# A change to a kernel

A Trainium2 kernel in raw Bass. Each change is traced through the code before it is run; then its result is given, and at the end why.

## The inputs

From the reference program:

~~~python
D_MODEL = 1024
BATCH = 1
SEQ = 256
DEPTH = 2
MEM_LEN = 256
HEAD_DIM = 64
SELF_WIDTH = 3 * D_MODEL // 4
N_MOBA_HEADS = SELF_WIDTH // HEAD_DIM
N_DIFF_HEADS = SELF_WIDTH // (2 * HEAD_DIM)
N_MEM_HEADS = 4
MEM_WIDTH = N_MEM_HEADS * HEAD_DIM
A_IN = 3 * SELF_WIDTH + MEM_WIDTH
B_IN = SELF_WIDTH + MEM_WIDTH
D_FF = 4 * D_MODEL
MOBA_BLOCK = 256
MOBA_TOPK = 3
Q_BLOCK = 128
MOBA_Q_CHUNK = 32
ROPE_THETA = 10000.0
EPS = 1e-6
NEG = -1e30
N_A_LAYERS = DEPTH // 2
N_B_LAYERS = DEPTH - N_A_LAYERS
DEPTH_2 = 1
CHUNK = 64
MIX_WIDTH = D_MODEL
A_WIDTH = MIX_WIDTH // 2
B_WIDTH = MIX_WIDTH - A_WIDTH
A_HEADS = A_WIDTH // HEAD_DIM
B_HEADS = B_WIDTH // HEAD_DIM
KV_LATENT = 128
IDX_HEADS = 4
IDX_DIM = 32
TOPK_MAX = 256
NUM_BUCKETS = 32
MAX_DISTANCE = 128
ROPE_BASE = 10000.0
RMS_EPS = 1e-6
GN_EPS = 1e-5
FFN_HIDDEN = ((-(-(8 * D_MODEL) // 3) + 255) // 256) * 256
IN_WIDTH = sum(IN_SIZES)
IN_OFFSETS = [int(o) for o in np.cumsum(IN_SIZES)[:-1]]
def setup_inputs(seed=0):
    out = dict(first_inputs(seed))
    for name, value in second_inputs(seed + 1).items():
        if name != "x":
            out[name + "_2"] = value
    return out
def setup_inputs(seed=0):
    import zlib
    import numpy as np
    out = dict(_drawn_inputs(seed))
    spreads = {}
    factors = {'a_lambda': 3.282,
     'a_mem_norm': 8.0,
     'kv_norm': 4.868,
     'b_norm_attn': 8.0,
     'b_mem_norm': 8.0,
     'q_norm_w_2': 8.0,
     'k_norm_w_2': 8.0,
     'kv_norm_w_2': 6.984,
     'rel_bias_2': 5.981,
     'ret_gn_w_2': 7.887,
     'ret_gn_b_2': 6.938,
     'norm2_w_2': 4.229}
    for name, (base, spread) in spreads.items():
        noise = np.random.default_rng([zlib.crc32(name.encode()), seed]).standard_normal(out[name].shape)
        drawn = base * np.exp(spread * noise) if base else spread * noise
        out[name] = __import__('jax').numpy.asarray(drawn.astype(out[name].dtype))
    for name, factor in factors.items():
        out[name] = (out[name] * factor).astype(out[name].dtype)
    return out
~~~

## The kernel

This version passes the check below. Parts that the changes do not touch are left out, as marked.

~~~python
from contextlib import ExitStack
import math
import numpy as np
import concourse.bass as bass
from concourse import mybir
F32 = mybir.dt.float32
F32R = mybir.dt.float32r
BF16 = mybir.dt.bfloat16
I32 = mybir.dt.int32
ACT = mybir.ActivationFunctionType
ALU = mybir.AluOpType
AX_X = mybir.AxisListType.X
P = 128
TOK = 256
NT = TOK // P
D = 1024
KT = D // P
DH = 64
COLS = 512
UK = 4
RING = 4
FRING = 3
AHEAD = 3
SELF = 768
DFF = 4096
CHUNKS = DFF // COLS
FFN = 2816
FCHUNK = 256
FCHUNKS = FFN // FCHUNK
# ... lines 30 to 44 left out
SMALL = 292
MOVES = {}
GAINS = ["a_mem_norm", "b_mem_norm", "a_norm_attn", "a_norm_mlp", "kv_norm", "b_norm_attn",
# ... lines 48 to 54 stand in the diff
    a = np.arange(half, dtype=np.float32)
    ten = np.float32(10000.0)
    out = {}
# ... lines 58 to 74 left out
def build(nc, A, out):
    UNITS = []
    def unit(w, rows, cols, nk=UK, gain=None):
# ... lines 78 to 83 left out
        else:
            at, parts = 0, []
# ... lines 86 to 89 left out
        un.n, un.nk, un.parts, un.gain = n, nk, parts, gain
        UNITS.append(un)
        return len(UNITS) - 1
    def chunk_units(w, cols, gain=None):
        return [unit(w, h * UK * P, cols, gain=None if gain is None else GAINS.index(gain) * KT + UK * h)
                for h in range(2)]
    STEPS = []
    count = Step()
    count.t, count.hi, count.chunk, count.s, count.o, count.resid = 0, 0, 0, 0, 0, 0
    count.rstd, count.rope, count.exp, count.relu2, count.osq, count.ss = 0, 0, 0, 0, 0, 0
    count.decayed, count.w, count.dots, count.rope_read = 0, 0, 0, 0
    count.up, count.inverse, count.sums = 0, 0, 0
    free = {}
    kinds = {}
    def add(kind):
        st = Step()
        kinds[kind] = kinds.get(kind, -1) + 1
        st.kind, st.name = kind, f"{kind} {kinds[kind]}"
        STEPS.append(st)
        return st
    def program(engine):
        steps = list(STEPS)
        at = {st.name: st for st in STEPS}
# ... lines 113 to 117 left out
    with ctx:
        def sb(name, shape, dt=F32):
            return ctx.enter_context(nc.sbuf_tensor(name, shape, dt))
        def sem(name):
            return ctx.enter_context(nc.semaphore(name))
# ... lines 123 to 127 left out
        set_hi, set_lo = ([s[:, :, part, :] for s in sets] for part in range(2))
        o_nat = sb("o_nat", [P, NT, D])
        zq = sb("zq", [P, 2, NT, COLS])
# ... lines 131 to 134 left out
        wT = sb("wT", [P, 2, COLS])
        memkv = sb("memkv", [P, 2, COLS])
        rope1 = sb("rope1_sb", [P, NT, 4 * 32])
        rope2 = sb("rope2_sb", [P, NT, 4 * 32])
        ident = sb("ident", [P, P])
# ... lines 140 to 147 left out
        selmask = sb("selmask", [P, NT, TOK], BF16)
        stat = sb("stat", [P, STATS])
        newton = sb("newton", [P, 2, 16])
        newton_dve = sb("newton_dve", [P, 2, 16])
        minus_half = sb("minus_half", [P, 16])
# ... lines 153 to 159 stand in the diff
        relu_dots = wT[:, :, :].rearrange("p a b -> p (a b)").rearrange("p (h n) -> p h n", h=4)
        score = [o_nat[:, 0, SMALL + 4:SMALL + 4 + P], e[:, 1, COLS - TOK:COLS]]
        work = wT[:, 1, COLS - TOK:COLS]
        btoep = [memkv[:, :, :].rearrange("p a b -> p (a b)").rearrange("p (h n) -> p h n", h=4),
                 set_lo[1][:, 0:4, :].bitcast(F32)]
        fgb = qk[:, 16:20, :].rearrange("p a b -> p (a b)")
        gn = zq[:, 0, :, :]
# ... lines 167 to 172 stand in the diff
        biasvec = e[0:8, 1, :]
        grow = [qk[0:len(group) * KT, 23 - i, 0:P] for i, group in enumerate((GAINS[:FIRST], GAINS[FIRST:]))]
        ncol = [0]
# ... lines 176 to 179 left out
        pb = lambda n: ctx.enter_context(nc.psum_tensor(n, [P, 2, COLS], F32))
        Pp, Tp, Sp, Op = pb("proj"), pb("turn"), pb("score"), pb("outp")
        Pb, Tb, Sb, Ob = ([pair[:, i, :] for i in range(2)] for pair in (Pp, Tp, Sp, Op))
# ... lines 183 to 192 left out
        mul_done = sem("mul_done")
        t_full = sem("t_full")
        t_hi = sem("t_hi")
        t_evac = [sem(f"t_evac{i}") for i in range(2)]
# ... lines 197 to 203 left out
        o_full = sem("o_full")
        osq_done = sem("osq_done")
        o_evac = sem("o_evac")
        resid_done = sem("resid_done")
        ss_done = sem("ss_done")
        rstd_done = sem("rstd_done")
        up_copied = sem("up_copied")
        up_added = sem("up_added")
# ... lines 212 to 218 stand in the diff
        sel_done = sem("sel_done")
        kava_done = sem("kava_done")
        ka_done = sem("ka_done")
# ... lines 222 to 249 left out
        def turned(n):
            return t_evac[n % 2], n // 2 + 1
        def t_use():
            n = count.t
            count.t += 1
            return n
        def turn_operand(src, half, gains, ready, set_free, cols=None):
            use = [t_use(), t_use()]
            for b in range(2):
                st = add("turn_operand")
                st.src, st.half, st.gains, st.ready, st.set_free = src, half, gains, ready, set_free
                st.b, st.use, st.hi = b, use, count.hi
            count.hi += 2
            return use
        split_next = [0]
        def split(u):
            while split_next[0] <= u:
                st = add("split")
                st.u = split_next[0]
                split_next[0] += 1
        def multiply(u, lhs, k0, use, bank, start, stop, hold=False, tiles=range(NT)):
            st = add("multiply")
            st.u, st.lhs, st.k0, st.use, st.bank, st.start = u, lhs, k0, use, bank, start
            st.stop, st.freed, st.tiles = stop, [free[bank, t] for t in range(NT)] if start else None, tiles
            if not hold:
                split(u + AHEAD)
        def multiply_around(action, *a):
            multiply(*a, hold=True, tiles=[0])
            done = action()
            multiply(*a, hold=True, tiles=[1])
            return done
        def half_around(action, us, h, lhs, use, bank="P"):
# ... lines 282 to 284 left out
        def evacuate(u, pieces, scale, slot_free=None, silu=False, bank="P"):
# ... lines 286 to 292 left out
        def rope_chunk(u, slot, table, scale, slot_free, bank="P"):
# ... lines 294 to 315 left out
        tok = lambda t: slice(t * P, (t + 1) * P)
        def pairs(a, first, n, scale=1.0):
# ... lines 318 to 336 left out
        ITEMS = []
# ... lines 338 to 378 left out
        def inverse_use(st, summed=True):
# ... lines 380 to 393 left out
        def statistics(src, ready, factor=None, kind="plain"):
            first, st = add("square_sum"), add("statistics")
            st.src, st.ready, st.n, st.ss, st.rs = src, ready, count.rstd, col(2), col(2)
            first.st = st
            st.what, st.factor = kind, factor
            if kind == "final":
                st.ss2, st.r2 = col(2), col(2)
            st.sums = count.ss + 1
            count.ss += 3 if kind == "final" else 2
            count.rstd += 2 if kind == "final" else 1
            st.n_done = count.rstd
            return st
        g_at = lambda name: GAINS.index(name) * KT
# ... lines 407 to 418 left out
        def mul_chunk_half(us, h, lhs, uses, bank="P", mixed=()):
# ... lines 420 to 467 left out
        multiply(v0[0], 0, 0, x1[0], "P", True, False, hold=True, tiles=[0])
# ... lines 469 to 471 left out
        multiply(v0[0], 0, 0, x1[0], "P", True, False, hold=True, tiles=[1])
# ... lines 473 to 486 left out
        r1 = rope_chunk(qk1[1], 1, rope1, rs_x, zfree[1])
# ... lines 488 to 500 left out
            multiply(memB[h], 1, UK * h, m1[h], "P", h == 0, h == 1, hold=True, tiles=[t])
# ... lines 502 to 553 left out
        (uses_a, r), mkB = finish_attention(A["a_w_out"][0], d[8:12], o8, memB[1], 1, g_at("a_norm_mlp"), vneed,
                                            memory_keys)
        zfree[1] = mkB + 1
        def mlp_units(w_up, w_down):
            base = len(UNITS)
            up = lambda j: [unit(w_up, h * UK * P, [(j * COLS, COLS)]) for h in range(2)]
            down = lambda j: [unit(w_down, j * COLS, [(c * COLS, COLS)]) for c in range(2)]
            up(0)
            for j in range(CHUNKS - 1):
                up(j + 1)
# ... lines 564 to 571 stand in the diff
                st.freed = [[free[b, t] for t in range(NT)] for b in "OS"]
            up_first(base, 0, [0], use0)
# ... lines 574 to 581 stand in the diff
            st.freed = [free["P", t] for t in range(NT)]
            st.w = (w_up, w_down)
            split_next[0] += 4 * (CHUNKS - 1)
            count.up += 2 * CHUNKS
            for t in range(NT):
                free["P", t] = (up_added, count.up - 1)
            return stt, base
        def mlp_end(base, gain, scale):
            ul = base + 4 * CHUNKS - 2
            mlp_step = STEPS[-1]
            uset, xset = mlp_step.uset, mlp_step.hset
# ... lines 593 to 599 left out
        sc, base = mlp(A["a_w_up"][0], A["a_w_down"][0], 0, uses_a, r, g_at("a_norm_mlp"))
        a0, r1, last = mlp_end(base, None, sc)
# ... lines 602 to 604 left out
        k0 = chunk_units(wkv, [(0, 512)], "kv_norm")
# ... lines 606 to 622 left out
        mul_chunk_half(k0, 1, 0, xb, mixed=(m[0], m[1]))
# ... lines 624 to 661 left out
        (uses_a, r), _ = finish_attention(A["b_w_out"][0], c[8:12], o8, last, 1, g_at("b_norm_mlp"), v_all,
                                          lambda: None)
        st = add("late_loads")
        st.o = count.o
        sc, base = mlp(A["b_w_up"][0], A["b_w_down"][0], 0, uses_a, r, g_at("b_norm_mlp"))
        a0, r1, last = mlp_end(base, g_at("norm1_w_2"), sc)
        w = A["w_in_2"][0]
        at = 512 + SMALL
# ... lines 670 to 685 left out
        small.chunk, small.ss, small.rs = ev.chunk, col(2), col(2)
# ... lines 687 to 728 left out
            multiply(us[h], 0, UK * h, use[h], "P", h == 0, h == 1, hold=True, tiles=[t])
# ... lines 730 to 733 left out
        kava.use, kava.s, kava.ss, kava.rs = sn_use, s_use((kava_done, 1)), col(2), col(2)
# ... lines 735 to 770 left out
        qn.chunk, qn.ss, qn.rs = ev.chunk, col(16), col(16)
        split(qa[1] + AHEAD)
        last = retention_out(3)
        group = add("group_center")
        group.o, group.mu, group.va, group.rs = last[1], col(16), col(16), col(16)
# ... lines 776 to 783 left out
        st = add("gain_load")
        st.free = zfree[0]
# ... lines 786 to 801 left out
        multiply(ua, 1, UK, o2, "P", True, False, hold=True, tiles=[0])
# ... lines 803 to 805 left out
        multiply(ua, 1, UK, o2, "P", True, False, hold=True, tiles=[1])
# ... lines 807 to 816 left out
        uses_a, r = out_tail(ub, (uc, 1, 0, o1), (ud, 1, 0, o1), 0, g_at("norm2_w_2"))
        fbase = len(UNITS)
        gate_up = lambda j: [unit_gate(j, h) for h in range(2)]
# ... lines 820 to 828 left out
        def unit_fdown(j):
            return unit(A["w_down_2"][0], j * FCHUNK, [(0, D)], nk=2)
        gate_up(0)
        for j in range(FCHUNKS - 1):
# ... lines 833 to 849 stand in the diff
        slot, prev, fills = [], [], []
        owner, filled = [None] * RING, [0] * RING
        for u in range(N_UNITS):
            s = u % RING if u < fbase else (fbase + (u - fbase) % FRING) % RING
# ... lines 854 to 871 left out
        def _(sp):
            def load(u):
# ... lines 874 to 877 left out
                for src, ks, cs in UNITS[u].parts:
                    sp.dma_start(dst[:, ks, cs], src).then_inc(landed[slot[u]], 16)
            def load_half(u, i):
                src, ks, cs = UNITS[u].parts[i]
# ... lines 882 to 913 left out
            def load_constants():
                load_gains(sp, 1)
                def spread(dst, src):
# ... lines 917 to 955 left out
            last = STEPS[-1]
# ... lines 957 to 962 left out
        def _(pool):
# ... lines 964 to 980 left out
            for st in program("POOL"):
# ... lines 982 to 1006 left out
                elif st.kind == "statistics":
# ... lines 1008 to 1012 left out
                    ins.then_inc(rstd_done, 1)
                    if st.what == "final":
                        pool.wait_ge(ss_done, st.sums + 2)
                        behind(inverse_rms(st.r2, st.ss2, D))
                        pool.tensor_tensor(st.rs, st.rs, st.r2, ALU.mult).then_inc(rstd_done, 1)
                elif st.kind == "diff_norm":
                    pool.wait_ge(osq_done, st.items[1].osq)
                    inverse_rms(st.ors, st.oss, P).then_inc(inverse_done, 1)
                elif st.kind == "small_norm":
# ... lines 1022 to 1027 stand in the diff
                    pool.wait_ge(gn_landed, 32)
                    behind(pool.tensor_tensor(y, y, gn[:, 0, :], ALU.mult))
                    behind(pool.tensor_tensor(y, y, gn[:, 1, :], ALU.add))
                    pool.wait_ge(*st.st.gate)
                    pool.tensor_tensor(y, y, zq[:, 1, 0, :], ALU.mult).then_inc(ob_done, 1)
        @block.scalar
        def _(act):
            def split_hi(u):
# ... lines 1036 to 1043 left out
                if prev[u] is not None:
                    act.wait_ge(mul_done, 2 * prev[u] + 2)
                hi_blocks(u, range(UNITS[u].nk)).then_inc(hi_done, 1)
            def hi_blocks(u, ks):
                g = UNITS[u].gain
                if g is None:
                    ks = slice(ks[0], ks[-1] + 1)
                    return act.activation(shaped(whi, u)[:, ks, :], shaped(raw, u)[:, ks, :], ACT.Copy)
                act.wait_ge(gain_cols, 1 if g < FIRST * KT else 3)
                for k in ks:
                    ins = act.activation(shaped(whi, u)[:, k, :], shaped(raw, u)[:, k, :], ACT.Copy,
                                         scale=gcol[:, g + k:g + k + 1])
                return ins
            def split_hi_loop(u, j, j0, per):
                act.wait_ge(landed[slot[u]], j * 32 + (32 * fills[u] - 32 * j0))
                act.wait_ge(mul_done, j * (2 * per) + (2 * prev[u] + 2 - 2 * per * j0))
                act.activation(shaped(whi, u), shaped(raw, u), ACT.Copy).then_inc(hi_done, 1)
            def mlp_chunk(st, j, peel, last=False):
                u0 = st.base + 2 + AHEAD + (4 * peel)
                one = (lambda u: split_hi(u)) if isinstance(j, int) else (lambda u: split_hi_loop(u, j, peel, 4))
                one(u0)
                if peel:
                    act.wait_ge(mul_done, j * 8 + (2 * st.base + 4))
# ... lines 1067 to 1073 left out
            def copy_crosses(multiplied, pairs):
                for q, pair in enumerate(pairs):
                    act.wait_ge(mul_done, multiplied + (q + 1))
                    act.activation(crosses[q], pair[:, :, TOK:2 * TOK], ACT.Copy).then_inc(up_copied, 1)
            def squares_hi(st, j, k0):
                for q in range(2):
# ... lines 1080 to 1104 stand in the diff
            load_gains(act, 0)
            act.wait_ge(consts_made, 1)
            act.activation(junk1[:], ident[:], ACT.Copy).then_inc(act_warm, 1)
            act.wait_ge(act_warm, 1)
            for st in program("ACT"):
# ... lines 1110 to 1130 left out
                elif st.kind == "turn_operand":
                    b = st.b
                    n = st.use[b]
                    act.wait_ge(t_full, n + 1)
                    if st.set_free and b == 0:
                        act.wait_ge(mul_done, st.set_free)
# ... lines 1137 to 1147 left out
                elif st.kind == "evacuate":
# ... lines 1149 to 1154 left out
                    for i, ((a, b), dst) in enumerate(st.pieces):
                        ins = act.activation(dst(t), banks[st.bank][t][:, a:b], ACT.Silu if st.silu else ACT.Copy,
                                             scale=st.scale.rs[:, t:t + 1])
# ... lines 1158 to 1175 left out
                elif st.kind == "exps":
# ... lines 1177 to 1180 left out
                    for c in range(2):
                        dst = e[:, it.buf, c * it.n:(c + 1) * it.n]
                        src = Sb[c][:, it.at:it.at + it.n] if it.kind == "mem" else dst
                        ins = act.activation(dst, src, ACT.Exp, bias=it.nm[:, c:c + 1],
                                             scale=1.0 if it.kind == "mem" else -1.0, accum_out=it.rs[:, c:c + 1])
# ... lines 1186 to 1217 left out
                elif st.kind == "retention_scores":
                    act.wait_ge(s_full, st.s + 2)
                    for a in range(2):
                        n = TOK - a * P
                        if st.p > 1:
                            act.wait_ge(o_full, ret_out[st.p - 2] + 1)
# ... lines 1224 to 1232 left out
                elif st.kind == "query_norm":
                    for t in range(NT):
                        act.wait_ge(chunk_evac, 2 * st.chunk + t + 1)
                        act.activation(query_sq[:, t, :], zq[:, 0, t, :], ACT.Square).then_inc(qsq_done, 1)
# ... lines 1237 to 1240 left out
                elif st.kind == "shared_kv":
                    s = st.s[0]
                    act.wait_ge(s_full, s + 1)
                    for t in range(NT):
                        act.activation(sn[:, t, 1, 0:DH], Sb[s % 2][:, t * P:t * P + DH], ACT.Copy)
                        ins = act.activation(v[:, t, 512:512 + DH], Sb[s % 2][:, t * P + DH:t * P + P], ACT.Copy)
                    ins.then_inc(kava_done, 1)
                elif st.kind == "mlp":
                    copy_crosses(2 * (st.base + 1), (Op, Sp))
                    mlp_chunk(st, 0, 0)
                    with act.Fori(1, CHUNKS - 2) as j:
# ... lines 1252 to 1264 stand in the diff
                if pair is not None:
                    pe.wait_ge(*pair)
            def wait_turned(n):
                wait(turned(n - 1))
                wait(turned(n))
            def products(out_, hi, lo, wh, wl, start, stop):
# ... lines 1271 to 1273 left out
            def half_unit(u, t, lhs, k0, out_, start, stop, ks=range(UK)):
                n = UNITS[u].n
                wh, wl = shaped(whi, u), shaped(wlo, u)
                for k in ks:
                    ins = products(out_[:, 0:n], set_hi[lhs][:, k0 + k, tok(t)], set_lo[lhs][:, k0 + k, tok(t)],
                                   wh[:, k, :], wl[:, k, :], start and k == 0, stop and k == UK - 1)
                if ks[-1] == UK - 1:
                    ins.then_inc(mul_done, 1)
# ... lines 1282 to 1293 left out
            def warm_up(n):
                for _ in range(n):
                    pe.transpose(Ob[1][:, 0:P], ident[:], ident[:])
            def turn_gains(group):
                n = (FIRST, len(GAINS) - FIRST)[group] * KT
                pe.wait_ge(gains_landed[group], 16 * (n // KT))
                if group:
                    pe.wait_ge(gain_cols, 1)
                pe.transpose(Sb[gain_s[group] % 2][:, 0:n], grow[group], ident[0:n, 0:n]).then_inc(s_full, 1)
            def turn_bank(n, src, tiles):
                for i, k in enumerate(tiles):
                    for t in range(NT):
# ... lines 1306 to 1313 stand in the diff
                    cols = slice((2 * q + i) * P, (2 * q + i + 1) * P)
                    for k in range(UK):
                        moving = sets[hset][:, UK * h + k, :, :].rearrange("p s n -> p (s n)")
                        pe.matmul(pair[:, i, :], wh[:, k, cols], moving, start=h == 0 and k == 0, stop=False)
                for i in range(2):
                    cols = slice((2 * q + i) * P, (2 * q + i + 1) * P)
                    for k in range(UK):
                        ins = pe.matmul(pair[:, i, 0:TOK], wl[:, k, cols], set_hi[hset][:, UK * h + k, :],
                                        start=False, stop=h == 1 and k == UK - 1)
                ins.then_inc(mul_done, 1)
            def mlp_chunk(st, j, peel, first):
                u0 = st.base + 2 + 4 * peel
                at = lambda base, per: j * per + (base - per * peel)
                for h in range(2):
                    u = u0 + h
                    pe.wait_ge(lo_done, at(u + 1, 4))
                    for q, pair in enumerate((Pp, Tp)):
                        if h == 0 and first and q == 0:
                            for t in range(NT):
                                wait(st.freed[t])
                        elif h == 0 and not first:
                            pe.wait_ge(up_added, j * 2 + (st.up0 + q + 1))
                        up_pair(u, h, q, st.hset, pair)
                pe.wait_ge(up_lo, j * 2 + (st.up0 + 2))
                for c, b in enumerate("SO"):
                    u = u0 + 2 + c
                    pe.wait_ge(lo_done, at(u + 1, 4))
                    if first:
# ... lines 1342 to 1356 stand in the diff
                                           set_lo[st.uset][:, k0 + k, tok(t)],
# ... lines 1358 to 1395 stand in the diff
                    pe.wait_ge(consts_landed, CONSTS)
                    pe.matmul(Sb[bias_s[0] % 2][0:8, :], rel8, onehot, start=True, stop=True).then_inc(s_full, 1)
                elif st.kind == "turn_operand":
                    n = st.use[st.b]
                    if st.b == 0:
                        wait(st.ready)
                    if n >= 2:
# ... lines 1403 to 1408 stand in the diff
                    else:
                        wait_turned(st.use)
                    if st.u == 0 and 0 in st.tiles:
                        first_half(st.lhs, banks[st.bank])
# ... lines 1413 to 1417 left out
                    for t in st.tiles:
# ... lines 1419 to 1421 left out
                        if st.start:
                            wait(st.freed[t])
                        half_unit(st.u, t, st.lhs, st.k0, banks[st.bank][t], st.start, st.stop)
                elif st.kind == "turn_heads":
# ... lines 1426 to 1428 left out
                    wait(turned(n - 2))
                    for i, b in enumerate(st.blocks):
                        ins = pe.transpose(Tb[n % 2][:, i * P:(i + 1) * P], st.src[:, t, b * P:(b + 1) * P], ident[:])
                    ins.then_inc(t_full, 1)
                elif st.kind == "scores":
                    wait_turned(max(it.need for it in st.items))
                    for c in range(2):
                        wait(st.s_free[c])
# ... lines 1437 to 1461 left out
                elif st.kind == "attend":
# ... lines 1463 to 1467 left out
                    O = Ob[it.o % 2]
# ... lines 1469 to 1506 left out
                elif st.kind == "shared_kv":
                    wait_turned(st.use)
                    s, freed = st.s
                    wait(freed)
# ... lines 1511 to 1514 left out
                elif st.kind == "retention_scores":
                    wait_turned(st.use)
                    for c in range(2):
                        wait(st.s_free[c])
# ... lines 1519 to 1524 left out
                elif st.kind == "retention_out":
                    pe.wait_ge(*st.need)
                    pe.wait_ge(masked, 2 * st.p + 2)
                    wait(st.o_free)
                    for t in range(NT):
                        for c in range(2):
                            h = 2 * st.p + c
                            for a in range(t + 1):
                                n = TOK - a * P
                                wt = ret[st.p % 2][a][:, c * n + (t - a) * P:c * n + (t - a + 1) * P]
# ... lines 1535 to 1546 stand in the diff
        @block.vector
        def _(dve):
            chain = [0]
            def behind(ins):
# ... lines 1551 to 1553 left out
            def split_lo(u, hi=None):
                if u >= N_UNITS:
                    return
                if u < HALVED:
                    for i, (made, done) in enumerate(((hi_half, lo_half), (hi_done, lo_done))):
                        dve.wait_ge(made, u + 1)
                        lo_blocks(u, range(2 * i, 2 * i + 2)).then_inc(done, 1)
                    return
                dve.wait_ge(hi_done, u + 1 if hi is None else hi)
                lo_blocks(u, range(UNITS[u].nk)).then_inc(lo_done, 1)
            def lo_blocks(u, ks):
                g = UNITS[u].gain
                if g is None:
                    ks = slice(ks[0], ks[-1] + 1)
# ... lines 1568 to 1587 left out
            def square_relu(st, j, pairs, before=None):
                for q, pair in enumerate(pairs):
                    if before is not None:
                        dve.wait_ge(up_lo, before * 2 + (st.up0 + q + 1))
                    dve.wait_ge(up_copied, j * 2 + (st.up0 + q + 1))
                    dve.tensor_tensor(squares[q], pair[:, :, 0:TOK], crosses[q], ALU.add).then_inc(up_added, 1)
                for q in range(2):
                    dve.wait_ge(up_added, j * 2 + (st.up0 + q + 1))
                    dve.scalar_tensor_tensor(out=squares[q], in0=squares[q], scalar=0.0, in1=squares[q],
                                             op0=ALU.max, op1=ALU.mult).then_inc(up_squared, 1)
            def squares_lo(st, j, k0):
                for q in range(2):
                    dve.wait_ge(up_hi, j * 2 + (st.up0 + q + 1))
# ... lines 1601 to 1618 stand in the diff
                split_lo(u0, hi(u0))
                squares_lo(st, j, UK)
                split_lo(u0 + 1, hi(u0 + 1))
                square_relu(st, j + 1, (Pp, Tp), j)
                split_lo(u0 + 2, hi(u0 + 2))
# ... lines 1624 to 1637 stand in the diff
                halves = lambda ap: ap.rearrange("p (h x d) -> p h x d", x=2, d=DH // 2)
                whole = lambda ap: ap.rearrange("p (h d) -> p h d", d=DH)
                dve.scalar_tensor_tensor(out=whole(t1), in0=whole(src), scalar=scale, in1=cos, op0=ALU.mult,
                                         op1=ALU.mult)
                for i in range(2):
                    sin = st.table[:, t, 64 + 32 * i:96 + 32 * i].unsqueeze(1).broadcast_to([P, nh, DH // 2])
                    last = dve.scalar_tensor_tensor(out=halves(t2)[:, :, i, :], in0=halves(src)[:, :, 1 - i, :],
                                                    scalar=scale, in1=sin, op0=ALU.mult, op1=ALU.mult)
                return last
            def rope_from_bank(st):
                t = st.t
                if t == 0:
                    dve.wait_ge(rstd_done, st.scale.n_done)
# ... lines 1651 to 1654 left out
                dve.wait_ge(mul_done, 2 * st.u + t + 1)
                if st.slot_free and t == 0:
                    dve.wait_ge(t_full, st.slot_free)
# ... lines 1658 to 1671 left out
            spread = lambda ap, n: ap.unsqueeze(2).broadcast_to([P, ap.shape[1], n])
            for st in program("DVE"):
# ... lines 1674 to 1865 left out
                elif st.kind == "retention_out":
# ... lines 1867 to 1869 left out
                    for t in range(NT):
                        at = 512 + st.p * P
# ... lines 1872 to 1875 left out
                elif st.kind == "group_center":
                    dve.wait_ge(o_evac, st.o)
                    for t in range(NT):
# ... lines 1879 to 1881 left out
                        dve.tensor_tensor(y, y, spread(mu, DH), ALU.subtract).then_inc(yc_done, 1)
# ... lines 1883 to 1889 left out
                elif st.kind == "group_scale":
                    group = st.st
                    for t in range(NT):
                        y = heads_view(o_nat[:, t, 512:1024])
                        dve.tensor_tensor(y, y, spread(group.rs[:, 8 * t:8 * t + 8], DH), ALU.mult).then_inc(yn_done, 1)
# ... lines 1895 to 1898 left out
                    behind(dve.tensor_tensor(y, y, gn[:, 0, :], ALU.mult))
                    behind(dve.tensor_tensor(y, y, gn[:, 1, :], ALU.add))
                elif st.kind == "group_gate":
# ... lines 1902 to 1914 stand in the diff
                        dve.wait_ge(mul_done, 2 * st.u + i + 1)
                        xs = x[:, t, c * COLS:(c + 1) * COLS]
                        dve.scalar_tensor_tensor(out=xs, in0=bank_of["SO"[c]][t][:], scalar=st.rs.rs[:, t:t + 1],
                                                 in1=xs, op0=ALU.mult, op1=ALU.add).then_inc(resid_done, 1)
# ... lines 1919 to 1930 left out
~~~

## The check

Each version is built for the chip and then run in the instruction-level simulator with its race detector on. The run must end, and the outputs must be finite and agree with the reference within bounds. A version can fail by a data race, a semaphore race, a deadlock, NaN or inf, wrong values, a read of memory that it has not written, or a refusal by the build. The simulator fills memory that was never written with NaN and refuses most reads of bytes that still belong to an earlier tile. The race detector takes semaphore waits and drains, with what follows from them, as order. Queue order serves between TensorE's matmuls and transposes, except in the row-tile case below; on another engine it does not order a compute instruction's write after an earlier compute instruction's read, whatever the distance. It also counts as data races, when nothing orders them, two engines on one PSUM bank and 32-partition quadrant, reads included; two matmuls from different row tiles of one tiling mode into one bank and quadrant; and two Pool instructions in which different Q7 cores both read or both write the same 16 partitions, the cores being counted from each operand's start partition. A wait on an engine's compute instruction covers its earlier compute instructions. Most reads of SBUF or PSUM bytes last written under another tensor's name are refused, padding included.

## Change 1, to the kernel above

~~~diff
--- before.py
+++ after.py
@@ -48,7 +48,7 @@
          "b_norm_mlp", "norm1_w_2", "final_norm", "norm2_w_2"]
 FIRST = 3
 HALVED = 2
-WARM = (30, 18)
+WARM = (17, 21)
 def shape_tables():
     half = DH // 2
     pos = np.arange(TOK, dtype=np.float32)[:, None]
@@ -153,7 +153,6 @@
         junk1 = sb("junk1", [P, P], BF16)
         mem_nat = o_nat
         rel8 = rt[0:32, 1, 0:8]
-        hidden = zq[:, 0, :, :]
         crosses, squares = ([zq[:, s, q, :].rearrange("p (b n) -> p b n", b=2) for q in range(2)] for s in range(2))
         zs = o_nat[:, 0, 0:2 * SMALL].rearrange("p (t n) -> p t n", t=2)
         sn = o_nat[:, 1, 0:768].rearrange("p (t b n) -> p t b n", t=2, b=3)
@@ -167,6 +166,9 @@
         ret = [[rt[:, 0, :], rt[:, 1, 0:TOK]], [e[:, 0, :], e[:, 1, 0:TOK]]]
         query_sq = zq[:, 1, :, :]
         junk = wT[:, :, :].rearrange("p a b -> p (a b)").bitcast(BF16).rearrange("p (t n) -> p t n", t=NT)
+        ones = wT[:, 0, 0:P]
+        diagonal = wT[:, 1, 0:TOK]
+        scale_row = memkv[:, 0, 0:TOK]
         lamrow = rt[:, 0, 0:256].rearrange("p (a b d) -> p a b d", a=2, b=2)
         lamprod = rt[:, 0, 256:384].rearrange("p (a d) -> p a d", a=2)
         onehot = e[0:32, 0, :]
@@ -212,7 +214,12 @@
         up_squared = sem("up_squared")
         up_hi = sem("up_hi")
         up_lo = sem("up_lo")
-        relu2_done = sem("relu2_done")
+        ones_made = sem("ones_made")
+        diagonal_made = sem("diagonal_made")
+        gate_scaled = sem("gate_scaled")
+        hidden_made = sem("hidden_made")
+        hidden_hi_done = sem("hidden_hi_done")
+        hidden_lo_done = sem("hidden_lo_done")
         silu_done = sem("silu_done")
         dots_done = sem("dots_done")
         dots_used = sem("dots_used")
@@ -564,8 +571,7 @@
                 down(j)
             down(CHUNKS - 1)
             return base
-        def mlp(w_up, w_down, hset, use0, r1, gain):
-            base = mlp_units(w_up, w_down)
+        def first_units(base, hset, use0, r1, gain, kind):
             def up_first(u, h, qs, use):
                 st = add("up_first")
                 st.u, st.h, st.qs, st.use, st.hset = u, h, qs, use, hset
@@ -574,8 +580,12 @@
             use1 = turn_operand(x, 1, [(gain, hset, UK)], (resid_done, r1.r + 2), 0)[-1]
             up_first(base, 0, [1], use0)
             split(base + AHEAD)
-            stt = statistics(x, (resid_done, r1.r + 2), kind="square")
+            stt = statistics(x, (resid_done, r1.r + 2), kind=kind)
             up_first(base + 1, 1, [0, 1], use1)
+            return stt
+        def mlp(w_up, w_down, hset, use0, r1, gain):
+            base = mlp_units(w_up, w_down)
+            stt = first_units(base, hset, use0, r1, gain, "square")
             split(base + 1 + AHEAD)
             st = add("mlp")
             st.base, st.hset, st.uset, st.up0 = base, hset, 1 - hset, count.up
@@ -833,17 +843,12 @@
             gate_up(j + 1)
             unit_fdown(j)
         unit_fdown(FCHUNKS - 1)
-        use1 = multiply_around(lambda: turn_operand(x, 1, [(g_at("norm2_w_2"), 0, UK)], (resid_done, r.r + 2), 0)[-1],
-                               fbase, 0, 0, uses_a, "O", True, False)
-        split(fbase + AHEAD)
-        rs_f = statistics(x, (resid_done, r.r + 2))
-        multiply(fbase + 1, 0, UK, use1, "O", False, True)
-        for t in range(NT):
-            free["O", t] = (relu2_done, count.relu2 + t + 1)
+        rs_f = first_units(fbase, 0, uses_a, r, g_at("norm2_w_2"), "plain")
+        st = add("spread_scale")
+        st.rs, st.use = rs_f, t_use()
         st = add("ffn")
-        st.base, st.uset, st.hset, st.t0, st.hi0 = fbase, 1, 0, count.t, count.hi
-        st.relu0, st.rs = count.relu2, rs_f
-        st.freed = {b: [free[b, t] for t in range(NT)] for b in "PSO"}
+        st.base, st.uset, st.hset, st.up0, st.spread = fbase, 1, 0, count.up, STEPS[-2].use
+        st.freed = [free["P", t] for t in range(NT)]
         st = add("store")
         st.u, st.rs, st.r = len(UNITS) - 1, rs_f, count.resid
         N_UNITS = len(UNITS)
@@ -1022,6 +1027,9 @@
                     inverse_of_sums(st, st.rs, st.ss, P)
                 elif st.kind == "shared_key_sum":
                     inverse_of_sums(st.st, st.st.rs, st.st.ss, DH)
+                elif st.kind == "spread_scale":
+                    pool.wait_ge(o_full, count.o)
+                    pool.memset(ones, 1.0).then_inc(ones_made, 1)
                 elif st.kind == "group_gate":
                     y = o_nat[:, 0, 512:1024]
                     pool.wait_ge(yn_done, 1)
@@ -1080,25 +1088,25 @@
                     act.wait_ge(up_squared, j * 2 + (st.up0 + q + 1))
                     act.activation(set_hi[st.uset][:, k0 + 2 * q:k0 + 2 * q + 2, :], squares[q], ACT.Copy)\
                        .then_inc(up_hi, 1)
-            def ffn_chunk(st, j, peel):
+            def ffn_chunk(st, j, peel, last=False):
                 u0 = st.base + 2 + AHEAD + 3 * peel
                 one = (lambda u: split_hi(u)) if isinstance(j, int) else (lambda u: split_hi_loop(u, j, peel, 3))
                 one(u0)
-                hidden_hi(st, j, 0, 1)
+                if peel:
+                    act.wait_ge(mul_done, j * 6 + (2 * st.base + 4))
+                hidden_hi(st, j, 0)
                 one(u0 + 1)
-                silu(st, j * 6 + (2 * st.base + 6))
+                copy_crosses(j * 6 + (2 * st.base + 6), (Pp, Tp))
                 one(u0 + 2)
-            def hidden_hi(st, j, k0, per):
-                for b in range(2):
-                    act.wait_ge(t_full, j * 2 + (st.t0 + b + 1))
-                    k = k0 + per * b
-                    act.activation(set_hi[st.uset][:, k:k + per, :], Tb[(st.t0 + b) % 2][:, 0:per * TOK], ACT.Copy)\
-                       .then_inc(t_hi, 1)
-            def silu(st, multiplied, bank=Pb):
-                for t in range(NT):
-                    act.wait_ge(mul_done, multiplied + (t + 1))
-                    act.activation(zq[:, 1, t, 0:FCHUNK], bank[t][:, 0:FCHUNK], ACT.Silu, scale=st.rs.rs[:, t:t + 1])\
-                       .then_inc(silu_done, 1)
+                silu(st, j + 1)
+                if last:
+                    hidden_hi(st, j + 1, 2)
+            def silu(st, j):
+                act.wait_ge(gate_scaled, j + 1)
+                act.activation(squares[0], squares[0], ACT.Silu).then_inc(silu_done, 1)
+            def hidden_hi(st, j, k0):
+                act.wait_ge(hidden_made, j + 1)
+                act.activation(set_hi[st.uset][:, k0:k0 + 2, :], squares[1], ACT.Copy).then_inc(hidden_hi_done, 1)
             def biases(h):
                 return bass.AP(bias_rows.tensor, h * P * 512 + P - 1, [[511, P], [P * 512, 4], [1, TOK]])
             banks = {"P": Pb, "S": Sb, "O": Ob}
@@ -1252,13 +1260,12 @@
                         mlp_chunk(st, j, 1)
                     mlp_chunk(st, CHUNKS - 2, CHUNKS - 2, last=True)
                 elif st.kind == "ffn":
-                    act.wait_ge(rstd_done, st.rs.n_done)
-                    silu(st, 2 * (st.base + 1), Ob)
+                    copy_crosses(2 * (st.base + 1), (Op, Sp))
+                    silu(st, 0)
                     ffn_chunk(st, 0, 0)
                     with act.Fori(1, FCHUNKS - 2) as j:
                         ffn_chunk(st, j, 1)
-                    ffn_chunk(st, FCHUNKS - 2, FCHUNKS - 2)
-                    hidden_hi(st, FCHUNKS - 1, 2, 1)
+                    ffn_chunk(st, FCHUNKS - 2, FCHUNKS - 2, last=True)
         @block.tensor
         def _(pe):
             def wait(pair):
@@ -1306,8 +1313,6 @@
                         at = (i * NT + t) * P
                         ins = pe.transpose(Tb[n % 2][:, at:at + P], src(t, k), ident[:])
                 ins.then_inc(t_full, 1)
-            def hidden_block(t, k):
-                return hidden[:, t, k * P:(k + 1) * P]
             def up_pair(u, h, q, hset, pair):
                 wh, wl = shaped(whi, u), shaped(wlo, u)
                 for i in range(2):
@@ -1342,15 +1347,12 @@
                         pe.wait_ge(up_added, st.up0 + 2 - c)
                     for t in range(NT):
                         half_unit(u, t, st.uset, UK, banks[b][t], first, False)
-            def hidden_operand(st, j):
-                for n in range(st.t0, st.t0 + 2):
-                    pe.wait_ge(t_evac[n % 2], j + (n // 2 + 1))
-            def ffn_down(st, u, k0, first, last, between=None):
+            def ffn_down(st, u, k0, first, last):
                 wh, wl = shaped(whi, u), shaped(wlo, u)
                 for c, b in enumerate("SO"):
                     for t in range(NT):
                         if first:
-                            wait(st.freed[b][t])
+                            pe.wait_ge(up_added, st.up0 + 2 - c)
                         for k in range(2):
                             cs = slice(c * COLS, (c + 1) * COLS)
                             ins = products(banks[b][t][:], set_hi[st.uset][:, k0 + k, tok(t)],
@@ -1358,38 +1360,28 @@
                                            wh[:, k, cs], wl[:, k, cs], first and k == 0, last and k == 1)
                         if last or c == 1:
                             ins.then_inc(mul_done, 1)
-                    if between and c == 0:
-                        between()
-            def ffn_turns(st, j):
-                pe.wait_ge(relu2_done, j * 2 + (st.relu0 + 2))
-                for b in range(2):
-                    n = st.t0 + b
-                    pe.wait_ge(t_evac[n % 2], j + n // 2)
-                    turn_bank(st.t0 + b, hidden_block, [b])
-            def ffn_chunk(st, j, peel, first, between=None):
+            def ffn_chunk(st, j, peel, first):
                 u0 = st.base + 2 + 3 * peel
                 at = lambda base, per: j * per + (base - per * peel)
                 for h in range(2):
                     u = u0 + h
                     pe.wait_ge(lo_done, at(u + 1, 3))
-                    for t in range(NT):
-                        if h == 0 and first:
-                            wait(st.freed["P"][t])
+                    for q, pair in enumerate((Pp, Tp)):
+                        if h == 0 and first and q == 0:
+                            for t in range(NT):
+                                wait(st.freed[t])
+                        elif h == 0 and first:
+                            wait(turned(st.spread))
                         elif h == 0:
-                            pe.wait_ge(relu2_done, at(st.relu0 + 2 * peel + t + 1, 2))
-                        half_unit(u, t, st.hset, UK * h, Pb[t], h == 0, h == 1)
-                    if h == 0:
-                        ffn_turns(st, j)
-                hidden_operand(st, j)
+                            pe.wait_ge(up_added, j * 2 + (st.up0 + q + 1))
+                        up_pair(u, h, q, st.hset, pair)
+                pe.wait_ge(hidden_lo_done, j + 1)
                 pe.wait_ge(lo_done, at(u0 + 3, 3))
-                ffn_down(st, u0 + 2, 0, first, False, between)
+                ffn_down(st, u0 + 2, 0, first, False)
             for st in program("PE"):
                 if st.kind == "setup":
                     pe.wait_ge(consts_made, 1)
                     warm_up(WARM[0])
-                elif st.kind == "first_gains":
-                    turn_gains(0)
-                    warm_up(WARM[1])
                 elif st.kind == "constants":
                     pe.wait_ge(consts_made, 3)
                     turn_gains(1)
@@ -1403,6 +1395,9 @@
                         wait(turned(n - 2))
                     k0 = UK * st.half + 2 * st.b
                     turn_bank(n, lambda t, k: st.src[:, t, k * P:(k + 1) * P], [k0, k0 + 1])
+                    if n == 1:
+                        turn_gains(0)
+                        warm_up(WARM[1])
                 elif st.kind == "multiply":
                     if isinstance(st.use, tuple):
                         wait(st.use)
@@ -1535,12 +1530,18 @@
                                 dst = Ob[st.o % 2][:, t * P + c * DH:t * P + (c + 1) * DH]
                                 ins = pe.matmul(dst, wt, v[:, a, h * DH:(h + 1) * DH], start=a == 0, stop=a == t)
                     ins.then_inc(o_full, 1)
+                elif st.kind == "spread_scale":
+                    n = st.use
+                    pe.wait_ge(ones_made, 1)
+                    pe.wait_ge(diagonal_made, NT)
+                    wait(turned(n - 2))
+                    pe.matmul(Tb[n % 2][:, 0:TOK], ones, diagonal, start=True, stop=True).then_inc(t_full, 1)
                 elif st.kind == "ffn":
                     ffn_chunk(st, 0, 0, True)
                     with pe.Fori(1, FCHUNKS - 2) as j:
                         ffn_chunk(st, j, 1, False)
-                    ffn_chunk(st, FCHUNKS - 2, FCHUNKS - 2, False, lambda: ffn_turns(st, FCHUNKS - 1))
-                    wait_turned(st.t0 + 2 * FCHUNKS - 1)
+                    ffn_chunk(st, FCHUNKS - 2, FCHUNKS - 2, False)
+                    pe.wait_ge(hidden_lo_done, FCHUNKS)
                     u = st.base + 3 * FCHUNKS - 1
                     pe.wait_ge(lo_done, u + 1)
                     ffn_down(st, u, 2, False, True)
@@ -1601,18 +1602,24 @@
                     ks = slice(k0 + 2 * q, k0 + 2 * q + 2)
                     dve.tensor_tensor(set_lo[st.uset][:, ks, :], squares[q], set_hi[st.uset][:, ks, :],
                                       ALU.subtract).then_inc(up_lo, 1)
-            def gated(st, j, bank=Pb):
-                for t in range(NT):
-                    dve.wait_ge(silu_done, j * 2 + (t + 1))
-                    dve.tensor_tensor(hidden[:, t, 0:FCHUNK], zq[:, 1, t, 0:FCHUNK], bank[t][:, FCHUNK:2 * FCHUNK],
-                                      ALU.mult).then_inc(relu2_done, 1)
-            def hidden_lo(st, j, k0, per):
-                for b in range(2):
-                    dve.wait_ge(t_hi, j * 2 + (st.hi0 + b + 1))
-                    ks = slice(k0 + per * b, k0 + per * b + per)
-                    dve.tensor_tensor(set_lo[st.uset][:, ks, :], Tb[(st.t0 + b) % 2][:, 0:per * TOK]
-                                      .rearrange("p (k n) -> p k n", k=per), set_hi[st.uset][:, ks, :],
-                                      ALU.subtract).then_inc(t_evac[(st.t0 + b) % 2], 1)
+            def gate_up(st, j, pairs, before=None):
+                if before is not None:
+                    dve.wait_ge(hidden_lo_done, before + 1)
+                dve.wait_ge(up_copied, j * 2 + (st.up0 + 1))
+                dve.tensor_tensor(squares[0], pairs[0][:, :, 0:TOK], crosses[0], ALU.add).then_inc(up_added, 1)
+                dve.wait_ge(up_added, j * 2 + (st.up0 + 1))
+                row = scale_row.unsqueeze(1).broadcast_to([P, 2, TOK])
+                dve.tensor_tensor(squares[0], squares[0], row, ALU.mult).then_inc(gate_scaled, 1)
+                dve.wait_ge(up_copied, j * 2 + (st.up0 + 2))
+                dve.tensor_tensor(squares[1], pairs[1][:, :, 0:TOK], crosses[1], ALU.add).then_inc(up_added, 1)
+            def gated(st, j):
+                dve.wait_ge(up_added, j * 2 + (st.up0 + 2))
+                dve.wait_ge(silu_done, j + 1)
+                dve.tensor_tensor(squares[1], squares[1], squares[0], ALU.mult).then_inc(hidden_made, 1)
+            def hidden_lo(st, j, k0):
+                dve.wait_ge(hidden_hi_done, j + 1)
+                dve.tensor_tensor(set_lo[st.uset][:, k0:k0 + 2, :], squares[1], set_hi[st.uset][:, k0:k0 + 2, :],
+                                  ALU.subtract).then_inc(hidden_lo_done, 1)
             def mlp_chunk(st, j, peel, last=False):
                 u0 = st.base + 2 + AHEAD + 4 * peel
                 hi = lambda u: j * 4 + (u + 1 - 4 * peel)
@@ -1624,14 +1631,17 @@
                 if last:
                     squares_lo(st, j + 1, 0)
                 split_lo(u0 + 3, hi(u0 + 3))
-            def ffn_chunk(st, j, peel):
+            def ffn_chunk(st, j, peel, last=False):
                 u0 = st.base + 2 + AHEAD + 3 * peel
                 hi = lambda u: j * 3 + (u + 1 - 3 * peel)
                 split_lo(u0, hi(u0))
-                hidden_lo(st, j, 0, 1)
+                hidden_lo(st, j, 0)
                 split_lo(u0 + 1, hi(u0 + 1))
+                gate_up(st, j + 1, (Pp, Tp), j)
+                split_lo(u0 + 2, hi(u0 + 2))
                 gated(st, j + 1)
-                split_lo(u0 + 2, hi(u0 + 2))
+                if last:
+                    hidden_lo(st, j + 1, 2)
             bank_of = {"P": Pb, "S": Sb, "O": Ob}
             def turn_pairs(st, t, nh, src, scale, t1, t2):
                 cos = st.table[:, t, 0:64].unsqueeze(1).broadcast_to([P, nh, DH])
@@ -1902,13 +1912,23 @@
                     y = o_nat[:, 1, 512:1024]
                     dve.wait_ge(*st.st.gate)
                     dve.tensor_tensor(y, y, zq[:, 1, 1, :], ALU.mult).then_inc(ob_done, 1)
+                elif st.kind == "spread_scale":
+                    n = st.use
+                    dve.wait_ge(rstd_done, st.rs.n_done)
+                    dve.wait_ge(o_full, count.o)
+                    for t in range(NT):
+                        dve.tensor_scalar(diagonal[:, tok(t)], ident[:], st.rs.rs[:, t:t + 1], None, ALU.mult)\
+                           .then_inc(diagonal_made, 1)
+                    dve.wait_ge(t_full, n + 1)
+                    dve.tensor_copy(scale_row, Tb[n % 2][:, 0:TOK]).then_inc(t_evac[n % 2], 1)
+                    dve.wait_ge(t_evac[n % 2], n // 2 + 1)
                 elif st.kind == "ffn":
-                    gated(st, 0, Ob)
+                    gate_up(st, 0, (Op, Sp))
+                    gated(st, 0)
                     ffn_chunk(st, 0, 0)
                     with dve.Fori(1, FCHUNKS - 2) as j:
                         ffn_chunk(st, j, 1)
-                    ffn_chunk(st, FCHUNKS - 2, FCHUNKS - 2)
-                    hidden_lo(st, FCHUNKS - 1, 2, 1)
+                    ffn_chunk(st, FCHUNKS - 2, FCHUNKS - 2, last=True)
                 elif st.kind == "store":
                     dve.wait_ge(rstd_done, st.rs.n_done)
                     for i, (c, t) in enumerate((c, t) for c in range(2) for t in range(NT)):
~~~

### Trace

1. Hunks in order.
- `WARM`: warm-up transpose counts.
- Names: `hidden` goes; `ones` and `diagonal` view `wT`, `scale_row` views `memkv`.
- Semaphores: `relu2_done` goes; six names come.
- `first_units` is split out of `mlp`; `split(base + 1 + AHEAD)` stays in `mlp`.
- FFN set-up: `multiply_around`, `split(fbase + AHEAD)` and `multiply(fbase + 1, ...)` are replaced by `first_units`, `spread_scale` and a new `ffn` step.
- Pool: memset of `ones`.
- ACT: `copy_crosses`, `silu` and `hidden_hi` per chunk.
- PE: `up_pair` into Pp/Tp, `ffn_down` without turns, the gains turn moved to `n == 1`, and a spread matmul into Tb.
- DVE: `gate_up`, `gated`, `hidden_lo`, and `spread_scale`.

2. Multiplication counts. `up_pair` adds one to `mul_done` per pair, so two per unit, and `ffn_down` adds two at `c == 1`. Chunk j+1 of the projection uses units base+2+3j and base+3+3j. `copy_crosses(j * 6 + (2 * st.base + 6))` waits for 2(base+3+3j)+q+1, which is pair q of the second unit. The first call, 2(base+1)+q+1, names unit base+1. Both are exact.

3. Are `crosses` and `squares` overwritten while still read? ACT writes `crosses` for j+1 after `hidden_hi(j)`, which waited `hidden_made` j+1; that follows both `up_added` increments of chunk j. DVE writes `squares` for j+1 after `hidden_lo_done` j+1, which follows `gated(j)`, ACT's copy and the subtraction. The lines `dve.wait_ge(hidden_lo_done, before + 1)` and `act.wait_ge(hidden_made, j + 1)` order these.

4. `set_hi[uset]` blocks 0:2. At j=1 ACT waits 2base+10, which is unit base+4, the down unit of chunk 0. At j=9 it waits 2base+58, unit base+28, the down unit of chunk 8. The last hidden goes to blocks 2:4, read with `k0=2`. At j=0 the earlier `copy_crosses` wait already lies past every older unit.

5. PSUM. In the first trip Pp waits `st.freed` and Tp waits `turned(st.spread)`. The other T bank belongs to the preceding turn, whose evacuation is awaited for the second half's operand (the PE body of `up_first` is left out). Later trips wait `up_added`, which follows the ACT copy. `ffn_down` starts S after up0+2 and O after up0+1, matching Sp as q=1 and Op as q=0. Accumulation: `start=h == 0 and k == 0` covers a whole bank for each i, the columns 0:512 in one product, so no later start clears a partial sum; the Trainium skill's PSUM page says such a clear reaches the whole bank.

6. `spread_scale`. Ones times a diagonal in two 128-column blocks gives the per-token scale on every partition. `STEPS[-2].use` is evaluated after `add("ffn")`, so it names `spread_scale`. DVE waits for `rstd_done` before writing `diagonal`, and PE waits for both `diagonal_made` increments and `ones_made`. The Tb read is followed by `t_evac`. `ones` is fp32 in SBUF, so Pool may write it. The wait by which Pool's statistics step covers the squares is left out.

7. The moved gains turn writes Sb after turn 1, which needs no earlier turn; its consumers wait `s_full`. No cycle appears in the printed lines.

8. Does every FFN unit still get its hi/lo split? Before the change, `split(fbase + AHEAD)` made splits through fbase+3. Then `multiply(fbase + 1, ...)` with `hold` false ran `split(u + AHEAD)`, making fbase+4. Engine code then started at `u0 = st.base + 2 + AHEAD`, i.e. fbase+5. After the change `first_units` runs only `split(base + AHEAD)`, through fbase+3. The next one, `split(base + 1 + AHEAD)`, runs in `mlp` after the call and has no counterpart in the FFN set-up: the lines from `rs_f = first_units(...)` go straight to `add("spread_scale")`, `add("ffn")` and `add("store")`. ACT and DVE still begin at fbase+5. No engine splits fbase+4.

9. Consequence, followed by count. Entering `ffn`, `hi_done` tops out at fbase+4. ACT splits fbase+5, giving fbase+5. DVE's `split_lo(fbase+5)` waits fbase+6. That is not yet a stop: ACT's `hidden_hi(0)` was already fed by `gated(0)`, then ACT splits fbase+6 after unit fbase+3 is multiplied (PE needs `lo_done` fbase+4, present). `hi_done` becomes fbase+6 and DVE continues, so `lo_done` is fbase+5.

10. PE's unit fbase+4 waits `lo_done` fbase+5 and passes on that wrong increment. Its slot, `(fbase + 4 % 3) % RING`, is that of fbase+1, so the down product reads that unit's old gate/up weights: finite and wrong. ACT then splits fbase+7, DVE finishes fbase+6, then `gate_up(1)`; its `split_lo(fbase+7)` needs fbase+8.

11. Middle trip: ACT passes `silu(1)` since `gate_scaled` is 2, then splits fbase+8 after unit fbase+5, whose `lo_done` fbase+6 is present. DVE moves on, always one split behind. The lag carries through the loop.

12. End. There are 2 + 10·3 + 1 = 33 units, fbase to fbase+32. At peel 9, u0 = fbase+32 is the last; `split_lo` of it waits `hi_done` fbase+33 = N_UNITS. ACT has made all splits but one, so the total is fbase+32. DVE stops there for ever, before `hidden_lo(st, 9, 0)`; PE waits `hidden_lo_done` 10, and the store never comes.

13. A possible earlier report: the raw slot of fbase+4 is loaded, and no split of fbase+4 waits for that landing before fbase+7 is loaded over it. Whether the load itself waits is in left-out lines, so this remains possible only.

14. Weighing. The missing split of fbase+4 is certain. It feeds wrong weights into the sum, but the run cannot reach a comparison, because DVE's last `hi_done` wait exceeds every increment made. A DMA write-over-write race on the raw slot is the rival. Forecast: the version should fail by hanging.

Verdict before the run: it deadlocks (chance of passing: 4 in 100).

### Result

The version deadlocked.

~~~text
DeadlockException: Deadlock detected!
simulate(): machine quiescent with 9 timeline(s) still parked — deadlock:
  The program has branches, so an instruction said to be still to come may never run.
  Core 0: DVE is stuck at I-7291 (TensorTensor, kernel.py:1569): hi_done (Sem111) is 144 and must be >= 145. Everything found on this core that adds to it has run; ACT I-1921 (Activation, kernel.py:1059) is the last in program order.
  Core 0: SP is stuck at I-512 (DMACopy, kernel.py:964): resid_done (Sem128) is 20 and must be >= 21. DVE I-7308 (TensorScalarPtr, kernel.py:1937) would add 1, but comes 10 instructions after I-7291, where DVE is stuck; 3 more instructions would add to it.
  Core 0: ACT is stuck at I-1930 (Activation, kernel.py:1106): gate_scaled (Sem138) is 10 and must be >= 11. DVE I-7298 (TensorTensor, kernel.py:1612) would add 1, but comes 4 instructions after I-7291, where DVE is stuck.
  Core 0: PL is stuck at I-7329 (EventSemaphore, just after kernel.py:1032): barrier_Pool_Activation_PE_DVE_SP_gather (Sem96) is 0 and must be >= 4. SP I-7326 (Drain, just after kernel.py:964) would add 1, but comes 5 instructions after I-512, where SP is stuck; 3 more instructions would add to it.
  Core 0: PE is stuck at I-5855 (EventSemaphore, just before kernel.py:1278): hidden_lo_done (Sem141
~~~

## Trying a fix

Steps 8, 9 and 12 found it: unit fbase+4 is never split. With 33 FFN units, DVE's final `split_lo` needs `hi_done` 145, equal to N_UNITS, while ACT has made 144. SP's `resid_done` and ACT's `gate_scaled` waits follow; the PE line is cut. The missing split must precede `spread_scale`, keeping `STEPS[-2]` valid.

~~~diff
--- before.py
+++ after.py
@@ -845,4 +845,5 @@
         unit_fdown(FCHUNKS - 1)
         rs_f = first_units(fbase, 0, uses_a, r, g_at("norm2_w_2"), "plain")
+        split(fbase + 1 + AHEAD)
         st = add("spread_scale")
         st.rs, st.use = rs_f, t_use()
~~~

The added call splits fbase+4, so engine code starting at fbase+5 finds the counts it expects and the last `hi_done` wait of 145 is met. The split waits only for unit fbase+1's products, which PE issues before `spread_scale`, so no cycle arises. The remaining risk is a race or wrong value in the new gate path or the reused banks that the deadlock hid; the printed waits show none. Chance of passing: 88 in 100.

The patched version passed the check.

The run confirms the split and its place; the patched version was not run on a chip. The patch cures the fault, adds no order beyond the missing split, and gives up no part of the change; the other `first_units` caller already has its split. "The split waits only for unit fbase+1's products" is false: its DVE half has `dve.wait_ge(hi_done, u + 1 if hi is None else hi)`, and ACT's landing wait is likely in left-out lines.

## Why change 1 failed

The deciding rule comes from the code: a wait must not exceed the increments made, and an engine loop that starts at a fixed unit relies on the set-up for all earlier ones. Before the change `multiply(fbase + 1, 0, UK, use1, "O", False, True)` protected these lines, through its unheld `split(u + AHEAD)`. A chip would hang too: the Trainium skill's hang page names unsatisfiable semaphore waits.

The trace in hindsight. The forecast was right. Step 8 decided it and step 12 gave the count; both hold, and the lag of steps 9 to 11 fits a stop in the last chunk. Step 10's stale weights for fbase+4 follow from the code, but the failing run reached no comparison. Step 13 rested on left-out load lines; no race was reported before the deadlock, and the restored split removes its ground. Steps 5 and 6 left the PE body of `up_first` and Pool's statistics wait open; the patched version passed with both as they were.

To carry over. When a set-up call whose side effect queues work ahead is replaced by a factored-out helper, count the units queued up to the hard-coded start of the loop, and compare the last loop wait with the total of increments made.
